# A change to a kernel

A Trainium2 kernel in Tile. Each change is traced through the code before it is run; then its result is given, and at the end why.

## The inputs

From the reference program:

~~~python
D_MODEL = 1024
BATCH = 1
SEQ = 1024
DEPTH = 2
CHUNK = 64
N_MIXERS = 2
N_S5 = (DEPTH + 1) // 2
N_GLA = DEPTH // 2
S5_GROUP = 16
S5_GROUPS = D_MODEL // S5_GROUP
S5_STATE = 64
DT_MIN = 1e-3
DT_MAX = 1e-1
GLA_HEADS = 4
GLA_QK = D_MODEL // 2
GLA_DK = GLA_QK // GLA_HEADS
GLA_DV = D_MODEL // GLA_HEADS
GLA_GATE_RANK = 16
GLA_GATE_TAU = 16.0
GLA_IN = 2 * GLA_QK + D_MODEL + GLA_GATE_RANK + D_MODEL
D_FF = 4 * D_MODEL
EPS = 1e-6
kernel_name = "chunk_causal_s5_gla_hybrid"
~~~

The reference program's inputs, by name, type and shape:

~~~text
x: float32 [1, 1024, 1024]
c: float32 [1, 1024]
w_ada: float32 [2, 1024, 6144]
b_ada: float32 [2, 6144]
norm_mix: float32 [2, 1024]
norm_mlp: float32 [2, 1024]
s5_a_re: float32 [1, 64, 64]
s5_a_im: float32 [1, 64, 64]
s5_log_dt: float32 [1, 64]
s5_b_re: float32 [1, 64, 64, 16]
s5_b_im: float32 [1, 64, 64, 16]
s5_c_re: float32 [1, 64, 16, 64]
s5_c_im: float32 [1, 64, 16, 64]
s5_d: float32 [1, 1024]
s5_w_glu: float32 [1, 1024, 2048]
gla_w_in: float32 [1, 1024, 3088]
gla_w_gate2: float32 [1, 16, 512]
gla_b_gate: float32 [1, 512]
gla_g_norm: float32 [1, 1024]
gla_w_out: float32 [1, 1024, 1024]
w_ff1: float32 [2, 1024, 4096]
w_ff2: float32 [2, 4096, 1024]
norm_final: float32 [1024]
~~~

## The kernel

This version passes the check below.

~~~python
import math
from contextlib import ExitStack
import concourse.bass as bass
import concourse.tile as tile
from concourse import mybir
from concourse.masks import make_identity
from concourse._compat import with_exitstack
F32 = mybir.dt.float32
F32R = mybir.dt.float32r
I32 = mybir.dt.int32
AF = mybir.ActivationFunctionType
ALU = mybir.AluOpType
PSUM = bass.MemoryType.PSUM
DRAM = bass.MemoryType.DRAM
P = 128
L = 1024
D = 1024
KT = D // P
NT = L // P
FF = 4096
TAU = 8
NWA = 5
WCOL = 1056
MAGIC = 12582912.0
EPS = 1e-6
PI = math.pi
TWO_PI = 6.283185
def _split12(v):
    m, e = math.frexp(v)
    return math.ldexp(round(math.ldexp(m, 12)), e - 12)
INV2PI = 1.0 / (2.0 * PI)
INV_A = _split12(INV2PI)
INV_B = _split12(INV2PI - INV_A)
INV_C = INV2PI - INV_A - INV_B
@with_exitstack
def trunk_kernel(ctx, tc, x, c, w_ada, b_ada, norm_mix, norm_mlp, s5_a_re, s5_a_im, s5_log_dt, s5_b_re, s5_b_im,
                 s5_c_re, s5_c_im, s5_d, s5_w_glu, gla_w_in, gla_w_gate2, gla_b_gate, gla_g_norm, gla_w_out,
                 w_ff1, w_ff2, norm_final, out, stop=None):
    nc = tc.nc
    V, S, G, T = nc.vector, nc.scalar, nc.gpsimd, nc.tensor
    cp = ctx.enter_context(tc.tile_pool(name="cp", bufs=1))
    dp = ctx.enter_context(tc.tile_pool(name="dp", bufs=1, space=DRAM))
    ps = ctx.enter_context(tc.tile_pool(name="ps", bufs=1, space=PSUM))
    wp = ctx.enter_context(tc.tile_pool(name="wp", bufs=1))
    def tt(out, a, b, op, e=None):
        (e or V).tensor_tensor(out=out, in0=a, in1=b, op=op)
    def stt(out, a, s, b, op0, op1):
        V.scalar_tensor_tensor(out=out, in0=a, scalar=s, in1=b, op0=op0, op1=op1)
    def ts(out, a, s1, op0, s2=None, op1=None, e=None):
        kw = {} if op1 is None else {"op1": op1}
        (e or V).tensor_scalar(out=out, in0=a, scalar1=s1, scalar2=s2, op0=op0, **kw)
    def act(out, a, f, **kw):
        S.activation(out=out, in_=a, func=f, **kw)
    def f32(ap):
        return ap.bitcast(F32)
    def bank(tag="mm"):
        return ps.tile([P, 512], F32, tag=tag, name=tag, bufs={"mm": 6, "tp": 2}[tag])
    def stg():
        return wp.tile([P, WCOL], F32, tag="stg", name="stg", bufs=3)
    def stage(src, view=None):
        t = stg()[:, :1024]
        nc.sync.dma_start(out=t if view is None else view(t), in_=src)
        return t
    wcount = [0]
    WB = [4]
    wcount = [0]
    WB = [4]
    def wsplit(src, view=None, n=1024, scale=None):
        if src is None:
            s = stg()
            for v, p in view:
                nc.sync.dma_start(out=v(s[:, :n]), in_=p)
            view = None
        else:
            s = stage(src, view)
        if scale is not None:
            tt(s, s, scale, ALU.mult)
        i = wcount[0] % (NWA + WB[0])
        wcount[0] += 1
        pool, nb = (pools["ww"], NWA) if i < NWA else (pools["mp"], WB[0])
        h = pool.tile([P, WCOL], F32R, tag="wh", name="wh", bufs=nb)
        l = pool.tile([P, WCOL], F32R, tag="wl", name="wl", bufs=nb)
        act(h[:, :n], s[:, :n], AF.Copy)
        tt(l[:, :n], s[:, :n], f32(h[:, :n]), ALU.subtract)
        return (h, l) if view is None else (view(h[:, :n]), view(l[:, :n]))
    def wk():
        return wp.tile([P, 1024], F32, tag="wk", name="wk", bufs=3)
    def row(src, tag="row", bufs=3):
        t = pools["ww"].tile([P, 1024], F32, tag=tag, name="row", bufs=bufs)
        nc.sync.dma_start(out=t, in_=src.to_broadcast([P, 1024]))
        return t
    ident = cp.tile([P, P], F32, name="ident")
    make_identity(nc, ident)
    def const(v, name):
        t = cp.tile([P, 1], F32, name=name)
        G.memset(t, v)
        return t
    k_half = cp.tile([P, 8], F32, name="k_half")
    G.memset(k_half, -0.5)
    k_pi2 = const(PI / 2, "k_pi2")
    def rstd_of(ss, n, r=None):
        r = r if r is not None else wp.tile(list(ss.shape), F32, tag="rs", name="rs", bufs=4)
        ts(r, ss, 1.0 / n, ALU.mult, EPS, ALU.add)
        tt(r, r, k_half[:, :ss.shape[1]], ALU.pow, G)
        return r
    def rms(xt, junk):
        ss = wp.tile([P, 1], F32, tag="ss", name="ss", bufs=4)
        act(junk, xt, AF.Square, accum_out=ss)
        return rstd_of(ss, D)
    modr = [[dp.tile([1, D], F32, name=f"mod{i}_{j}") for j in range(6)] for i in range(2)]
    crow = cp.tile([KT, P], F32, name="crow")
    nc.sync.dma_start(out=crow, in_=c.rearrange("o (k p) -> (o k) p", p=P))
    ct_ps = bank("tp")
    T.transpose(ct_ps[:, :KT], crow, ident[:KT, :KT])
    csil = cp.tile([P, KT], F32, name="csil")
    act(csil, ct_ps[:, :KT], AF.Silu)
    csb = cp.tile([P, KT, 32], F32, name="csb")
    V.tensor_copy(out=csb, in_=csil.unsqueeze(2).to_broadcast([P, KT, 32]))
    ones = cp.tile([P, 32], F32, name="ones")
    G.memset(ones, 1.0)
    def ada_dve(l, j):
        acc = pools["ww"].tile([P, 1024], F32, tag="nrow", name="adacc", bufs=1)
        for kt in range(KT):
            w = stage(w_ada[l, kt * P:(kt + 1) * P, 1024 * j:1024 * (j + 1)])
            if kt == 0:
                ts(acc, w, csil[:, 0:1], ALU.mult)
            else:
                stt(acc, w, csil[:, kt:kt + 1], acc, ALU.mult, ALU.add)
        bt = wk()[:32, :]
        nc.sync.dma_start(out=bt, in_=b_ada[l:l + 1, 1024 * j:1024 * (j + 1)].to_broadcast([32, 1024]))
        for q in range(2):
            pst = bank()
            T.matmul(pst[:32, :], ones, acc[:, 512 * q:512 * (q + 1)], start=True, stop=True)
            tt(bt[:, 512 * q:512 * q + 512], pst[:32, :], bt[:, 512 * q:512 * q + 512], ALU.add)
        nc.sync.dma_start(out=modr[l][j], in_=bt[0:1, :])
    def gscale(i, j, norm):
        g = row(modr[i][j])
        n = row(norm, tag="nrow", bufs=1)
        stt(g, g, 1.0, n, ALU.add, ALU.mult)
        return g
    def norm_T(xt, g, sh, evac):
        h = wk()
        r = rms(xt, h)
        stt(h, xt, r, g, ALU.mult, ALU.mult)
        tt(h, h, sh, ALU.add, G)
        for q in range(2):
            pt = bank("tp")
            for k in range(4):
                T.transpose(pt[:, P * k:P * k + P], h[:, P * (4 * q + k):P * (4 * q + k + 1)], ident)
            evac(q, pt.rearrange("p (k t) -> p k t", k=4))
    def hsplit(hd, ld, src):
        act(hd, src, AF.Copy)
        tt(ld, src, f32(hd), ALU.subtract)
    def mm3(pst, ah, al, bh, bl, first, last):
        T.matmul(pst, ah, bh, start=first, stop=False)
        T.matmul(pst, ah, bl, start=False, stop=False)
        T.matmul(pst, al, bh, start=False, stop=last)
    x0 = x[0].rearrange("(c t) d -> c t d", t=TAU)
    def big():
        return wp.tile([P, NT, D], F32, tag="big", name="big", bufs=1)
    xb = big()
    pools = {}
    def openp(name, side):
        pools[name] = tc.alloc_tile_pool(name=name, bufs=1, side=side, reuse_waits="tile")
        return pools[name]
    zp = openp("zp", "right")
    sp = openp("sp", "left")
    spb = openp("spb", "left")
    NG2 = 32
    NB = 3
    NU = 3
    prow = sp.tile([96, P], F32, name="prow")
    nc.sync.dma_start(out=prow[0:32, :], in_=s5_a_re[0].rearrange("(q r) p -> q (r p)", r=2))
    nc.sync.dma_start(out=prow[32:64, :], in_=s5_a_im[0].rearrange("(q r) p -> q (r p)", r=2))
    ldt = sp.tile([96, 2], F32, name="ldt")
    nc.sync.dma_start(out=ldt[64:96, :], in_=s5_log_dt[0:1, :].rearrange("o (q r) -> (o q) r", r=2))
    V.tensor_copy(out=prow[64:96, :].rearrange("q (r p) -> q r p", r=2),
                  in_=ldt[64:96, :].unsqueeze(2).to_broadcast([32, 2, 64]))
    drow = sp.tile([8, P], F32, name="drow")
    nc.sync.dma_start(out=drow, in_=s5_d[0:1, :].rearrange("o (b d) -> (o b) d", d=P))
    Eb = [spb.tile([P, 2, 4, 2, P], F32, name=f"Eb{i}") for i in range(NB)]
    bcs = []
    for i, (sb, sc) in enumerate(((s5_b_re, s5_c_re), (s5_b_im, s5_c_im))):
        e = Eb[i].rearrange("p a q r k -> p (a q r k)")
        cv = e[32:64, :].rearrange("q (h r p) -> q h r p", r=2, h=16)
        bcs.append((e[0:32, :].rearrange("q (x h) -> q h x", h=16), cv.rearrange("q h r p -> q h (r p)")))
        nc.sync.dma_start(out=e[0:32, :], in_=sb[0].rearrange("(q r) p h -> q (r p h)", r=2))
        for r in range(2):
            nc.sync.dma_start(out=cv[:, :, r, :], in_=sc[0].rearrange("(q r) h p -> q r h p", r=2)[:, r])
    arow = sp.tile([24, P], F32, name="arow")
    nc.sync.dma_start(out=arow[0:16, :], in_=b_ada[0:1, 0:2048].rearrange("o (b d) -> (o b) d", d=P))
    nc.sync.dma_start(out=arow[16:24, :], in_=norm_mix[0:1, :].rearrange("o (b d) -> (o b) d", d=P))
    ada_w = {}
    for kt in range(KT):
        for hf in range(2):
            n = 2 * kt + hf
            if n < 3:
                w = stg()[:, :1024]
            elif n < 12:
                w = zp.tile([P, 1024], F32, tag="pz", name="wada", bufs=9)
            elif n == 15:
                w = spb.tile([P, 2, 4, P], F32, tag="LBT", name="LBT", bufs=NB).rearrange("p i q k -> p (i q k)")
            else:
                w = spb.tile([P, 8, P], F32, tag="U", name="U", bufs=NU).rearrange("p g k -> p (g k)")
            nc.sync.dma_start(out=w, in_=w_ada[0, kt * P:(kt + 1) * P, 1024 * hf:1024 * (hf + 1)])
            ada_w[kt, hf] = w
        nc.sync.dma_start(out=xb[:, 7 - kt, :], in_=x0[:, kt, :])
    pt = bank("tp")
    T.transpose(pt[:, :96], prow, ident[:96, :96])
    par = sp.tile([P, 3, NG2], F32, name="par")
    act(par, pt[:, :96].rearrange("p (a q) -> p a q", a=3), AF.Copy)
    ar, ai, ld = par[:, 0, :], par[:, 1, :], par[:, 2, :]
    BT = sp.tile([P, NG2, 2, 16], F32, name="BT")
    CT = sp.tile([P, NG2, 2, 16], F32, name="CT")
    for i in range(2):
        for j, dst in enumerate((BT, CT)):
            pt = bank("tp")
            for h in range(16):
                T.transpose(pt[:, 32 * h:32 * h + 32], bcs[i][j][:, h],
                            ident[32 * j:32 * j + 32, 32 * j:32 * j + 32])
            act(dst[:, :, i, :], pt.rearrange("p (h q) -> p q h", h=16), AF.Copy)
    dexp = sp.tile([8, 2, 4, 32], F32, name="dexp")
    G.memset(dexp, 0.0)
    dcol = sp.tile([P, 2, 8], F32, name="dcol")
    pt = bank("tp")
    for r in range(2):
        V.tensor_copy(out=dexp[:, r, :, 0:16], in_=drow.rearrange("b (q r h) -> b q r h", q=4, r=2)[:, :, r, :])
        T.transpose(pt[:, 8 * r:8 * r + 8], dexp[:, r].rearrange("b q x -> b (q x)"), ident[:8, :8])
    act(dcol, pt[:, :16].rearrange("p (r b) -> p r b", r=2), AF.Copy)
    mask = sp.tile([P, 16], F32, name="mask")
    V.tensor_reduce(out=mask, in_=ident.rearrange("k (q x) -> k x q", q=4)[:, 0:16, :], op=ALU.add,
                    axis=mybir.AxisListType.X)
    kd = dp.tile([8, 32, 8, 240], F32, name="kd")
    zpad = sp.tile([32, 1, 112], F32, name="zpad")
    G.memset(zpad, 0.0)
    nc.sync.dma_start(out=kd.rearrange("b x g k -> (b x g) k").rearrange("(p r) k -> p r k", p=32)[:, :, 0:112], in_=zpad.to_broadcast([32, 64, 112]))
    abk = bank()
    for kt in range(KT):
        for i in range(4):
            T.matmul(abk[32 * i:32 * i + 32, :], csb[:, kt, :],
                     ada_w[kt, i // 2][:, 512 * (i % 2):512 * (i % 2) + 512], start=(kt == 0), stop=(kt == KT - 1))
    n_s = [0]
    def small(shape, dt=F32):
        n_s[0] += 1
        return sp.tile(shape, dt, name=f"s{n_s[0]}")
    def rnd(a):
        k = small(list(a.shape))
        ts(k, a, MAGIC, ALU.add)
        ts(k, k, MAGIC, ALU.subtract)
        return k
    def expo(v, shape):
        ts(v, v, -87.0, ALU.max, 88.0, ALU.min)
        n = small(shape)
        ts(n, v, 1.4426950408889634, ALU.mult)
        n = rnd(n)
        r = small(shape)
        stt(r, n, -0.693359375, v, ALU.mult, ALU.add)
        stt(r, n, 2.12194440e-4, r, ALU.mult, ALU.add)
        q = small(shape)
        ts(q, r, 1.0 / 5040, ALU.mult)
        for k in (720.0, 120.0, 24.0, 6.0, 2.0, 1.0):
            stt(q, q, 1.0 / k, r, ALU.add, ALU.mult)
        ts(n, n, 8388608.0, ALU.mult, 1065353216.0, ALU.add)
        ni = small(shape, I32)
        V.tensor_copy(out=ni, in_=n)
        p2 = f32(ni)
        e = small(shape)
        stt(e, q, 1.0, p2, ALU.add, ALU.mult)
        em = small(shape)
        tt(em, q, p2, ALU.mult)
        stt(em, p2, -1.0, em, ALU.add, ALU.add)
        return e, em
    sh1 = [P, NG2]
    dt, _ = expo(ld, sh1)
    vv = small([P, 2, NG2])
    tt(vv[:, 0, :], ar, dt, ALU.mult)
    ts(vv[:, 1, :], vv[:, 0, :], 8.0, ALU.mult)
    ph = small(sh1)
    tt(ph, ai, dt, ALU.mult)
    mags, ems = expo(vv, [P, 2, NG2])
    mag, mag8, em1 = mags[:, 0, :], mags[:, 1, :], ems[:, 0, :]
    pa = small(sh1, F32R)
    V.tensor_copy(out=pa, in_=ph)
    pb = small(sh1)
    tt(pb, ph, f32(pa), ALU.subtract)
    s1 = small(sh1)
    ts(s1, f32(pa), INV_A, ALU.mult)
    k = rnd(s1)
    tt(s1, s1, k, ALU.subtract)
    sm = small(sh1)
    ts(sm, pb, INV_B, ALU.mult)
    stt(sm, f32(pa), INV_C, sm, ALU.mult, ALU.add)
    stt(sm, pb, INV_A, sm, ALU.mult, ALU.add)
    stt(sm, f32(pa), INV_B, sm, ALU.mult, ALU.add)
    thi = small(sh1)
    tt(thi, s1, sm, ALU.add)
    ts(thi, thi, 768.0, ALU.add)
    ts(thi, thi, 768.0, ALU.subtract)
    tlo = small(sh1)
    tt(tlo, s1, thi, ALU.subtract)
    tt(tlo, tlo, sm, ALU.add)
    tsum = small(sh1)
    tt(tsum, thi, tlo, ALU.add)
    sn = small(sh1)
    act(sn, tsum, AF.Sin, scale=PI)
    ta = small(sh1)
    act(ta, tsum, AF.Abs)
    cn = small(sh1)
    act(cn, ta, AF.Sin, scale=-PI, bias=k_pi2)
    s2 = small(sh1)
    stt(s2, sn, 2.0, sn, ALU.mult, ALU.mult)
    sth = small(sh1)
    stt(sth, sn, 2.0, cn, ALU.mult, ALU.mult)
    cth = small(sh1)
    ts(cth, s2, -1.0, ALU.mult, 1.0, ALU.add)
    Lr = small([P, 9, NG2])
    Li = small([P, 9, NG2])
    G.memset(Lr[:, 0, :], 1.0)
    G.memset(Li[:, 0, :], 0.0)
    tt(Lr[:, 1, :], mag, cth, ALU.mult)
    tt(Li[:, 1, :], mag, sth, ALU.mult)
    nr = small(sh1)
    tt(nr, em1, cth, ALU.mult)
    tt(nr, nr, s2, ALU.subtract)
    ni = Li[:, 1, :]
    den = small(sh1)
    t1 = small(sh1)
    tt(den, ar, ar, ALU.mult)
    tt(t1, ai, ai, ALU.mult)
    tt(den, den, t1, ALU.add)
    rden = small(sh1)
    V.reciprocal(out=rden, in_=den)
    fr = small([P, 2, NG2])
    tt(fr[:, 0, :], nr, ar, ALU.mult)
    tt(t1, ni, ai, ALU.mult)
    tt(fr[:, 0, :], fr[:, 0, :], t1, ALU.add)
    tt(fr[:, 1, :], ni, ar, ALU.mult)
    tt(t1, nr, ai, ALU.mult)
    tt(fr[:, 1, :], fr[:, 1, :], t1, ALU.subtract)
    for i in range(2):
        tt(fr[:, i, :], fr[:, i, :], rden, ALU.mult)
    def tmp(tag="tmp"):
        return (spb if tag == "tmp" else sp).tile([P, 512], F32, tag=tag, name=tag, bufs=6 if tag == "tmp" else 3)
    def cmul(orr, oi, a_r, a_i, b_r, b_i, view, e=None, tag="tmp"):
        for o, p, q, op in ((orr, b_r, b_i, ALU.subtract), (oi, b_i, b_r, ALU.add)):
            t0, t1 = view(tmp(tag)), view(tmp(tag))
            tt(t0, a_r, p, ALU.mult, e)
            tt(t1, a_i, q, ALU.mult, e)
            tt(o, t0, t1, op, e)
    for lo, n in ((1, 1), (2, 2), (4, 4)):
        sh = [P, n, NG2]
        cmul(Lr[:, lo + 1:lo + 1 + n, :], Li[:, lo + 1:lo + 1 + n, :],
             Lr[:, lo:lo + 1, :].to_broadcast(sh), Li[:, lo:lo + 1, :].to_broadcast(sh),
             Lr[:, 1:1 + n, :], Li[:, 1:1 + n, :],
             lambda t: t[:, :n * NG2].rearrange("p (a q) -> p a q", a=n))
    Ln = small([P, 8, NG2])
    ts(Ln, Lr[:, 0:8, :], -1.0, ALU.mult)
    BB = sp.tile([P, NG2, 3, 16], F32, name="BB")
    fsh = [P, NG2, 16]
    cmul(BB[:, :, 0, :], BB[:, :, 1, :],
         fr[:, 0, :].unsqueeze(2).to_broadcast(fsh), fr[:, 1, :].unsqueeze(2).to_broadcast(fsh),
         BT[:, :, 0, :], BT[:, :, 1, :], lambda t: t.rearrange("p (q h) -> p q h", h=16))
    G.tensor_copy(out=BB[:, :, 2, :], in_=BB[:, :, 0, :])
    cF = small([P, 16])
    cC = small([P, 8])
    for i in range(16):
        G.memset(cF[:, i:i + 1], 8.0 * i)
    for i in range(8):
        G.memset(cC[:, i:i + 1], 128.0 * i)
    def phases(cc, n):
        sh = [P, NG2, n]
        a = small(sh)
        ccb = cc.unsqueeze(1).to_broadcast(sh)
        tt(a, thi.unsqueeze(2).to_broadcast(sh), ccb, ALU.mult)
        k = tmp()[:, :NG2 * n].rearrange("p (q n) -> p q n", n=n)
        ts(k, a, MAGIC, ALU.add)
        ts(k, k, MAGIC, ALU.subtract)
        tt(a, a, k, ALU.subtract)
        tt(k, tlo.unsqueeze(2).to_broadcast(sh), ccb, ALU.mult)
        tt(a, a, k, ALU.add)
        return a
    aF = phases(cF, 16)
    aC = phases(cC, 8)
    pt = bank("tp")
    T.transpose(pt[:, :24], arow, ident[:24, :24])
    acol = small([P, 24])
    act(acol, pt[:, :24], AF.Copy)
    mask8 = small([P, 8])
    V.tensor_reduce(out=mask8, in_=ident.rearrange("k (g h) -> k g h", g=8), op=ALU.add, axis=mybir.AxisListType.X)
    sel = small([P, 8, 16])
    V.tensor_reduce(out=sel[:, 0, :], in_=ident.rearrange("k (g h) -> k h g", g=8), op=ALU.add,
                    axis=mybir.AxisListType.X)
    V.tensor_copy(out=sel[:, 1:8, :], in_=sel[:, 0:1, :].to_broadcast([P, 7, 16]))
    mrow = tmp()
    act(mrow, abk, AF.Copy)
    pt = bank("tp")
    for k in range(4):
        T.transpose(pt[:, P * k:P * k + P], mrow[:, P * k:P * k + P], ident)
    mc = small([P, 2, 8])
    tt(mc.rearrange("p j (i k) -> p (j i) k", k=4), pt.rearrange("p (k i x) -> p i k x", k=4, x=32)[:, :, :, 0],
       acol[:, 0:16].rearrange("p (i k) -> p i k", k=4), ALU.add)
    stt(mc[:, 1, :], mc[:, 1, :], 1.0, acol[:, 16:24], ALU.add, ALU.mult)
    mx = small([P, 2, 8, 8])
    tt(mx, mc.unsqueeze(2).to_broadcast([P, 2, 8, 8]),
       mask8.unsqueeze(1).unsqueeze(3).to_broadcast([P, 2, 8, 8]), ALU.mult)
    pt = bank("tp")
    T.matmul(pt[:, 0:128], sel.rearrange("p t h -> p (t h)"), mx.rearrange("p i g b -> p (i g b)"), start=True,
             stop=True)
    gs = small([P, 2, 8, 8])
    act(gs.rearrange("p i g b -> p (i g b)"), pt[:, 0:128], AF.Copy)
    ss = small([P, 8])
    for t in range(TAU):
        act(wk(), xb[:, t, :], AF.Square, accum_out=ss[:, t:t + 1])
    rs = rstd_of(ss, D, small([P, 8]))
    for i in range(NB):
        G.memset(Eb[i], 0.0)
    rot = {}
    def rotation(b):
        sh = [P, 4, 8, 16]
        rt = zp.tile([P, 2, 512], F32, tag="pz", name="rot", bufs=9)
        a = tmp()
        a4 = a.rearrange("p (q c f) -> p q c f", q=4, c=8)
        tt(a4, aC[:, 4 * b:4 * b + 4, :].unsqueeze(3).to_broadcast(sh),
           aF[:, 4 * b:4 * b + 4, :].unsqueeze(2).to_broadcast(sh), ALU.add)
        k = tmp()
        ts(k, a, MAGIC, ALU.add)
        ts(k, k, MAGIC, ALU.subtract)
        tt(a, a, k, ALU.subtract)
        act(rt[:, 1, :], a, AF.Sin, scale=TWO_PI)
        act(rt[:, 0, :], a, AF.Abs)
        act(rt[:, 0, :], rt[:, 0, :], AF.Sin, scale=-TWO_PI, bias=k_pi2)
        rot[b] = rt
    zt, UU, LT, TB, XX = {}, {}, {}, {}, {}
    def feed(b):
        un = wk().rearrange("p (g k) -> p g k", g=8)
        tt(un.rearrange("c g (t h) -> c t g h", h=16),
           xb[:, :, P * b:P * b + P].rearrange("c t (g h) -> c t g h", h=16),
           rs.unsqueeze(2).unsqueeze(3).to_broadcast([P, 8, 8, 16]), ALU.mult, G)
        U = spb.tile([P, 8, P], F32, tag="U", name="U", bufs=NU)
        for hf in range(2):
            pt = bank("tp")
            for g in range(4):
                g8 = 4 * hf + g
                T.transpose(pt[:, P * g:P * g + P], un[:, g8, :], ident)
            for g in range(4):
                g8 = 4 * hf + g
                act(U[:, g8, :], pt[:, P * g:P * g + P], AF.Identity,
                    scale=gs[:, 1, g8, b:b + 1], bias=gs[:, 0, g8, b:b + 1])
        UU[b] = U
    def tables(b):
        q0 = 4 * b
        qs = slice(q0, q0 + 4)
        sh = [P, 4, 8, 16]
        E = stg()[:, :1024].rearrange("p (i q k) -> p i q k", i=2, q=4)
        v4 = lambda t: t.rearrange("p (q k h) -> p q k h", q=4, k=8)
        Lq = [t[:, 0:8, qs].rearrange("p k q -> p q k").unsqueeze(3).to_broadcast(sh) for t in (Lr, Li, Ln)]
        Rq = [t[:, 1:9, qs].rearrange("p k q -> p q k").unsqueeze(3).to_broadcast(sh) for t in (Lr, Li)]
        Cq = [CT[:, qs, i, :].unsqueeze(2).to_broadcast(sh) for i in range(2)]
        Bq = [BB[:, qs, i, :].unsqueeze(2).to_broadcast(sh) for i in range(2)]
        t = [tmp() for _ in range(4)]
        for tx, a_, b_ in ((t[0], Cq[0], Lq[0]), (t[1], Cq[1], Lq[1]), (t[2], Cq[1], Lq[2]), (t[3], Cq[0], Lq[1])):
            tt(v4(tx), a_, b_, ALU.mult)
        Ef = E.rearrange("p i q k -> p i (q k)")
        tt(Ef[:, 0, :], t[0], t[1], ALU.subtract, G)
        tt(Ef[:, 1, :], t[2], t[3], ALU.subtract, G)
        eb = Eb[b % NB]
        for r in range(2):
            rr = slice(64 * r, 64 * r + 64)
            act(eb[rr, :, :, r, :], E[rr], AF.Copy)
        LB = stg()[:, :1024].rearrange("p (i q k) -> p i q k", i=2, q=4)
        LBf = LB.rearrange("p i q (k h) -> p i q k h", k=8)
        cmul(LBf[:, 0], LBf[:, 1], Bq[0], Bq[1], Rq[0], Rq[1], v4, G, 'tmpg')
        LBT = spb.tile([P, 2, 4, P], F32, tag="LBT", name="LBT", bufs=NB)
        for i in range(2):
            pt = bank("tp")
            for q in range(4):
                T.transpose(pt[:, P * q:P * q + P], LB[:, i, q, :], ident)
            act(LBT[:, i].rearrange("p q k -> p (q k)"), pt, AF.Copy)
        Kp = bank("tp")
        for q in range(4):
            for i in range(2):
                T.matmul(Kp[32 * q:32 * q + 32, 0:256], BB[:, q0 + q, i:i + 2, :].rearrange("p i h -> p (i h)"),
                         eb[:, i, q].rearrange("p r k -> p (r k)"), start=(i == 0), stop=(i == 1))
        Kv = Kp[:, 0:256].rearrange("p (r k) -> p r k", r=2)
        Ks = sp.tile([P, 2, P], F32, tag="Ks", name="Ks", bufs=2)
        act(Ks[:, :, 16:], Kv[:, :, 16:], AF.Copy)
        for r in range(2):
            stt(Ks[:, r, 0:16], mask, dcol[:, r, b:b + 1], Kv[:, r, 0:16], ALU.mult, ALU.add)
        for r in range(2):
            nc.sync.dma_start(out=kd[b].rearrange("x (q r) k -> r q x k", r=2)[r, :, :, 112:240], in_=Ks[:, r, :])
        Tb = spb.tile([P, 8, P], F32, tag="Tb", name="Tb", bufs=NB)
        k0 = kd[b, 0:16, :, 0:P]
        nc.sync.dma_start(out=Tb, in_=bass.AP(k0.tensor, k0.offset, [[16, TAU]] + [list(v) for v in k0.ap]))
        LT[b], TB[b] = LBT, Tb
    def states(b):
        U, LBT = UU[b], LT[b]
        qs = slice(4 * b, 4 * b + 4)
        Sp = [bank(), bank()]
        for q in range(4):
            for i in range(2):
                for r in range(2):
                    T.matmul(Sp[i][64 * r:64 * r + 64, P * q:P * q + P], LBT[:, i, q, 64 * r:64 * r + 64],
                             U[:, 2 * q + r, :], start=True, stop=True)
        cs_, sn_ = rot[b][:, 0, :], rot[b][:, 1, :]
        W = spb.tile([P, 2, 512], F32, tag="W", name="W", bufs=1)
        t = [tmp() for _ in range(4)]
        tt(t[0], Sp[0], cs_, ALU.mult)
        tt(t[1], Sp[1], sn_, ALU.mult)
        tt(t[2], Sp[1], cs_, ALU.mult)
        tt(t[3], Sp[0], sn_, ALU.mult)
        tt(W[:, 0, :], t[0], t[1], ALU.add)
        tt(W[:, 1, :], t[2], t[3], ALU.subtract)
        R8 = spb.tile([P, 4, P], F32, tag="R8", name="R8", bufs=1)
        act(R8, mag8[:, qs].unsqueeze(2).to_broadcast([P, 4, P]), AF.Copy)
        G.memset(R8[:, :, 0:1], 0.0)
        for i in range(2):
            V.tensor_tensor_scan(out=W[:, i, :], data0=R8.rearrange("p q c -> p (q c)"), data1=W[:, i, :],
                                 initial=0.0, op0=ALU.mult, op1=ALU.add)
        X = spb.tile([P, 2, 4, P], F32, tag="X", name="X", bufs=2)
        G.memset(X[:, :, :, 0:1], 0.0)
        vc = lambda a: a.rearrange("p (q c) -> p q c", q=4)[:, :, 0:127]
        t = [tmp() for _ in range(4)]
        tt(t[0], W[:, 0, :], cs_, ALU.mult)
        tt(t[1], W[:, 1, :], sn_, ALU.mult)
        tt(t[2], W[:, 1, :], cs_, ALU.mult)
        tt(t[3], W[:, 0, :], sn_, ALU.mult)
        tt(X[:, 0, :, 1:], vc(t[0]), vc(t[1]), ALU.subtract)
        tt(X[:, 1, :, 1:], vc(t[2]), vc(t[3]), ALU.add)
        XX[b] = X
    def output(b):
        U, Tb, X, eb = UU[b], TB[b], XX[b], Eb[b % NB]
        Yp = [bank(), bank()]
        for q in range(4):
            y = Yp[q // 2][:, 256 * (q % 2):256 * (q % 2) + 256]
            for r in range(2):
                T.matmul(y[:, P * r:P * r + P], U[:, 2 * q + r, :], Tb[:, 2 * q + r, :],
                         start=(q % 2 == 0 and r == 0), stop=False)
            for i in range(2):
                T.matmul(y, X[:, i, q, :], eb[:, i, q].rearrange("p r k -> p (r k)"), start=False,
                         stop=(q % 2 == 1 and i == 1))
        z = zp.tile([P, 8, P], F32, tag="pz", name="z", bufs=9)
        zv = z.rearrange("c t (m g h) -> c m g t h", m=2, h=16)
        for m in range(2):
            act(zv[:, m], Yp[m].rearrange("c (g t h) -> c g t h", g=4, t=8), AF.Gelu_apprx_tanh)
        zt[b] = z
    feed(0)
    tables(0)
    rotation(0)
    feed(1)
    tables(1)
    for b in range(1, 8):
        rotation(b)
    for b in range(9):
        if b < 8:
            states(b)
        if b > 0:
            output(b - 1)
        if b + 2 < 8:
            feed(b + 2)
            tables(b + 2)
    if stop == "z":
        for b in range(8):
            nc.sync.dma_start(out=out[0].rearrange("(c t) d -> c t d", t=8)[:, :, P * b:P * b + P], in_=zt[b])
        spb.release()
        sp.release()
        zp.release()
        return
    spb.release()
    sp.release()
    openp("ww", "left")
    hp = openp("hp", "left")
    def hT():
        return [[hp.tile([P, 4, KT, P], F32R, tag="hT", name="hT", bufs=4) for _ in range(2)] for _ in range(2)]
    zT = hT()
    def ztrans(t):
        for q in range(2):
            pt = bank("tp")
            for k in range(4):
                T.transpose(pt[:, P * k:P * k + P], zt[4 * q + k][:, t, :], ident)
            hsplit(zT[t // 4][0][:, t % 4, 4 * q:4 * q + 4, :], zT[t // 4][1][:, t % 4, 4 * q:4 * q + 4, :],
                   pt.rearrange("p (k t) -> p k t", k=4))
    def wset(src):
        w = []
        for k2 in range(4):
            w.append(wsplit(src[2 * k2 * P:(2 * k2 + 2) * P].rearrange("(k p) n -> p k n", p=P),
                            lambda a: a.rearrange("p (k n) -> p k n", k=2)))
        return [(w[kt // 2][0][:, kt % 2, :], w[kt // 2][1][:, kt % 2, :]) for kt in range(KT)]
    def tok_mm(pst, hT_, t, w, cs=slice(None)):
        hh, hl = (hT_[t // 4][i][:, t % 4] for i in range(2))
        for kt in range(KT):
            mm3(pst, hh[:, kt, :], hl[:, kt, :], w[kt][0][:, cs], w[kt][1][:, cs], kt == 0, kt == KT - 1)
    xs = [[dp.tile([P, D], F32, name=f"xs{i}_{t}") for t in range(NT)] for i in (0, 2)]
    xs1 = dp.tile([L, D], F32, name="xs1")
    def put(hT_, t):
        def evac(q, src):
            ks = slice(4 * q, 4 * q + 4)
            hsplit(hT_[t // 4][0][:, t % 4, ks, :], hT_[t // 4][1][:, t % 4, ks, :], src)
        return evac
    def put_natural(hT_, t):
        def evac(q, src):
            ks = slice(4 * q, 4 * q + 4)
            for hf in range(2):
                v = [hT_[hf][i].rearrange("p T k (c t) -> p t k T c", t=TAU)[:, t, ks] for i in range(2)]
                hsplit(v[0], v[1], src[:, :, 64 * hf:64 * hf + 64].rearrange("p k (T c) -> p k T c", c=16))
        return evac
    hM = None
    for j in range(4):
        if j == 0:
            ztrans(0)
            ztrans(1)
        wg = []
        for k2 in range(4):
            src = s5_w_glu[0, 2 * k2 * P:(2 * k2 + 2) * P, :].rearrange("(k p) (v n) -> p k v n", p=P, v=2)
            h, l = wsplit(None, [(lambda a, k=k: a.rearrange("p (k v n) -> p k v n", k=2, v=2)[:, k],
                                  src[:, k, :, 256 * j:256 * j + 256]) for k in range(2)])
            wg += [(h[:, 512 * k:512 * k + 512], l[:, 512 * k:512 * k + 512]) for k in range(2)]
        if j == 0:
            ada_dve(0, 2)
            gt1 = row(modr[0][2])
        js = slice(256 * j, 256 * j + 256)
        for t in range(NT):
            pst = bank()
            tok_mm(pst, zT, t, wg)
            if j == 0 and t + 2 < NT:
                ztrans(t + 2)
            sg = pools["ww"].tile([P, 256], F32, tag="sg", name="sg", bufs=3)
            act(sg, pst[:, 256:], AF.Sigmoid)
            tt(sg, pst[:, 0:256], sg, ALU.mult)
            tt(sg, sg, gt1[:, js], ALU.mult)
            xv = xb[:, 7 - t, :]
            tt(xv[:, js], xv[:, js], sg, ALU.add)
            if j == 3:
                if stop == "xa0":
                    nc.sync.dma_start(out=out[0].rearrange("(c t) d -> c t d", t=TAU)[:, t, :], in_=xv)
                    continue
                nc.sync.dma_start(out=xs[0][t], in_=xv)
                hM = hM or hT()
                norm_T(xv, g2, sh2, put(hM, t))
        if j == 0:
            zp.release()
            openp("mp", "right")
        if j < 3:
            ada_dve(0, 3 + j)
        if j == 2:
            g2 = gscale(0, 4, norm_mlp[0:1, :])
            sh2 = row(modr[0][3])
    pools["mp"].release()
    if stop == "xa0":
        hp.release()
        pools["ww"].release()
        return
    NF = 2
    NFB = FF // (NF * P)
    def mlp(i, hT_, extra, finish):
        mp = openp("mp", "right")
        WB[0] = 2
        gt2 = None
        acc = big()
        for fb in range(NFB):
            w1 = [wsplit(w_ff1[i].rearrange("(k p) f -> p k f", p=P)[:, :, P * f:P * f + P],
                         lambda a: a.rearrange("p (k f) -> p k f", k=KT)) for f in range(NF * fb, NF * fb + NF)]
            a2 = [[mp.tile([P, L], F32R, tag=n, name=n, bufs=NF) for n in ("a2h", "a2l")] for f in range(NF)]
            order = [(f, hf) for hf in range(2) for f in range(NF)] if fb == 0 else \
                    [(f, hf) for f in range(NF) for hf in range(2)]
            for f, hf in order:
                ah, al = a2[f]
                pst = bank()
                for kt in range(KT):
                    mm3(pst, w1[f][0][:, kt, :], w1[f][1][:, kt, :], hT_[hf][0][:, :, kt, :],
                        hT_[hf][1][:, :, kt, :], kt == 0, kt == KT - 1)
                sq = mp.tile([P, 512], F32, tag="sq", name="sq", bufs=2)
                act(sq, pst, AF.Relu)
                stt(sq, pst, 0.0, sq, ALU.max, ALU.mult)
                hs = slice(512 * hf, 512 * hf + 512)
                act(ah[:, hs], sq, AF.Copy)
                tt(al[:, hs], sq, f32(ah[:, hs]), ALU.subtract)
            last = fb == NFB - 1
            w2 = [wsplit(w_ff2[i, P * f:P * f + P, :], scale=gt2 if last else None)
                  for f in range(NF * fb, NF * fb + NF)]
            extra(fb)
            for t in range(NT):
                tsl = slice(P * t, P * t + P)
                for dh in range(2):
                    ds_ = slice(512 * dh, 512 * dh + 512)
                    pst = bank()
                    for f in range(NF):
                        mm3(pst, a2[f][0][:, tsl], a2[f][1][:, tsl], w2[f][0][:, ds_], w2[f][1][:, ds_],
                            f == 0, f == NF - 1)
                    if fb == 0:
                        act(acc[:, t, ds_], pst, AF.Copy)
                    else:
                        tt(acc[:, t, ds_], pst, acc[:, t, ds_], ALU.add)
                if last:
                    finish(t, acc[:, t, :])
            if fb == NFB - 2:
                gt2 = row(modr[i][5])
                for t in range(NT):
                    xr = wk()
                    nc.sync.dma_start(out=xr, in_=xs[i][t])
                    tt(acc[:, t, :], acc[:, t, :], gt2, ALU.mult, G)
                    tt(acc[:, t, :], acc[:, t, :], xr, ALU.add)
        mp.release()
    hG = []
    rows1 = {}
    def ex0(fb):
        if fb % 2 and fb < 12:
            ada_dve(1, fb // 2)
        if fb == NFB - 1:
            rows1["g"] = gscale(1, 1, norm_mix[1:2, :])
            rows1["s"] = row(modr[1][0])
    def fin0(t, xv):
        if stop == "xb0":
            nc.sync.dma_start(out=out[0].rearrange("(c t) d -> c t d", t=TAU)[:, t, :], in_=xv)
            return
        nc.sync.dma_start(out=xs1.rearrange("(c t) d -> c t d", t=TAU)[:, t, :], in_=xv)
        if not hG:
            hG.append(hT())
        norm_T(xv, rows1["g"], rows1["s"], put_natural(hG[0], t))
    mlp(0, hM, ex0, fin0)
    if stop == "xb0":
        hp.release()
        pools["ww"].release()
        return
    hG = hG[0]
    mp = openp("mp", "right")
    NH = 4
    qT = mp.tile([P, NH, L], F32, name="qT")
    m1 = cp.tile([P, P], F32, name="m1")
    G.memset(m1, 1.0)
    G.affine_select(out=m1, in_=m1, compare_op=ALU.is_gt, fill=0.0, base=0, pattern=[[-1, P]], channel_multiplier=1)
    G.memset(m1[64:128, 0:64], 0.0)
    ind = cp.tile([P, 2], F32, name="ind")
    G.memset(ind, 0.0)
    G.memset(ind[0:64, 0:1], 1.0)
    G.memset(ind[64:128, 1:2], 1.0)
    w2a = cp.tile([17, 512], F32, name="w2a")
    nc.sync.dma_start(out=w2a[0:16, :], in_=gla_w_gate2[0])
    nc.sync.dma_start(out=w2a[16:17, :], in_=gla_b_gate[0:1, :])
    w_in = gla_w_in[0]
    WB[0] = 0
    wq = []
    def qweights(f):
        wq.append(wsplit(w_in.rearrange("(k p) f -> p k f", p=P)[:, :, P * f:P * f + P],
                         lambda a: a.rearrange("p (k f) -> p k f", k=KT)))
    def queries(f, hf, th=None):
        w = wq[f]
        n = 512 if th is None else 256
        pst = bank()
        for kt in range(KT):
            hv = [hG[hf][i][:, :, kt, :] for i in range(2)]
            qo = qT[:, f, 512 * hf:512 * hf + 512]
            if th is not None:
                hv = [v.rearrange("p T (c t) -> p T c t", t=TAU)[:, :, :, 4 * th:4 * th + 4] for v in hv]
                qo = qo.rearrange("p (c t) -> p c t", t=TAU)[:, :, 4 * th:4 * th + 4]
            mm3(pst[:, :n], w[0][:, kt, :], w[1][:, kt, :], hv[0], hv[1], kt == 0, kt == KT - 1)
        act(qo, pst[:, :n] if th is None else pst[:, :n].rearrange("p (c t) -> p c t", t=4), AF.Copy,
            scale=float(P) ** -0.5)
    for f in range(3):
        qweights(f)
    for th in range(2):
        for f in range(3):
            for hf in range(2):
                queries(f, hf, th)
    vo = big()
    for j in range(2):
        w = wset(w_in[:, 1024 + 512 * j:1536 + 512 * j])
        for t in range(NT):
            pst = bank()
            tok_mm(pst, hG, t, w)
            act(vo[:, t, 512 * j:512 * j + 512], pst, AF.Copy)
    wkk = []
    for k2 in range(4):
        parts = []
        for j in range(2):
            for o, n, c0 in ((0, 256, 512 + 256 * j), (256, 8, 2048 + 8 * j)):
                parts.append((lambda a, o=o, n=n, j=j: a.rearrange("p (k m) -> p k m", k=2)[:, :, 264 * j + o:264 * j + o + n],
                              w_in[2 * k2 * P:2 * k2 * P + 2 * P, c0:c0 + n].rearrange("(k p) n -> p k n", p=P)))
        h, l = wsplit(None, parts, 1056)
        wkk += [(h[:, 528 * k:528 * k + 528], l[:, 528 * k:528 * k + 528]) for k in range(2)]
    qweights(3)
    gn = row(gla_g_norm[0:1, :])
    kz = [mp.tile([P, 2, 512], F32, name=f"kz{i}") for i in range(2)]
    for i in range(2):
        G.memset(kz[i], 0.0)
    kcs = pools["ww"].tile([P, 1024], F32, tag="nrow", name="kcs", bufs=1)
    decs = {}
    def keys(t):
        kc = kcs[:, 512 * (t % 2):512 * (t % 2) + 512]
        gl = mp.tile([P, 16], F32, tag="gl", name="gl", bufs=2)
        for j in range(2):
            pst = bank()
            tok_mm(pst[:, 0:264], hG, t, wkk, slice(264 * j, 264 * j + 264))
            act(gl[:, 8 * j:8 * j + 8], pst[:, 256:264], AF.Copy)
            act(kc[:, 256 * j:256 * j + 256], pst[:, 0:256], AF.Copy)
        pt = bank("tp")
        T.transpose(pt[:16, :P], gl, ident)
        gT = mp.tile([17, P], F32, tag="gT", name="gT", bufs=2)
        G.memset(gT, 1.0)
        act(gT[0:16, :], pt[:16, :P], AF.Copy)
        zp_ = bank("tp")
        T.matmul(zp_, gT, w2a, start=True, stop=True)
        e1 = wk()[:, :512]
        act(e1, zp_, AF.Abs)
        act(e1, e1, AF.Exp, scale=-1.0)
        act(e1, e1, AF.Ln, bias=1.0)
        stt(e1, zp_, 0.0, e1, ALU.min, ALU.subtract)
        rp = bank("tp")
        T.matmul(rp, m1, e1, start=True, stop=True)
        ge = bank("tp")
        for h in range(NH):
            T.matmul(ge[:, 2 * h:2 * h + 2], e1[:, P * h:P * h + P], ind, start=True, stop=True)
        ek = wk()[:, :512]
        act(ek, rp, AF.Exp, scale=1.0 / 16.0)
        dec = mp.tile([P, NH, 2], F32, tag="dec", name="dec", bufs=3)
        act(dec, ge[:, 0:8].rearrange("p (h c) -> p h c", h=NH), AF.Exp, scale=1.0 / 16.0)
        decs[t] = dec
        for c2 in range(2):
            cr = slice(64 * c2, 64 * c2 + 64)
            tt(kz[t % 2][cr, c2, :], kc[cr, :], ek[cr, :], ALU.mult)
    Ss = [None]
    def attend(t):
        kzt, dec = kz[t % 2], decs[t]
        op = [bank(), bank()]
        for c2 in range(2):
            S_new = mp.tile([P, NH, 256], F32, tag="S", name="S", bufs=2)
            for hp2 in range(2):
                kvp = bank()
                for hh in range(2):
                    h = 2 * hp2 + hh
                    T.matmul(kvp[:, 256 * hh:256 * hh + 256], kzt[:, c2, P * h:P * h + P],
                             vo[:, t, 256 * h:256 * h + 256], start=True, stop=True)
                for hh in range(2):
                    h = 2 * hp2 + hh
                    if Ss[0] is None:
                        act(S_new[:, h, :], kvp[:, 256 * hh:256 * hh + 256], AF.Copy)
                    else:
                        stt(S_new[:, h, :], Ss[0][:, h, :], dec[:, h, c2:c2 + 1],
                            kvp[:, 256 * hh:256 * hh + 256], ALU.mult, ALU.add)
            n0 = P * t + 64 * c2
            for h in range(NH):
                T.matmul(op[h // 2][64 * c2:64 * c2 + 64, 256 * (h % 2):256 * (h % 2) + 256],
                         qT[:, h, n0:n0 + 64], S_new[:, h, :], start=True, stop=True)
            Ss[0] = S_new
        ssq = wp.tile([P, NH], F32, tag="ss4", name="ss4", bufs=2)
        for h in range(NH):
            o_h = op[h // 2][:, 256 * (h % 2):256 * (h % 2) + 256]
            act(pools["ww"].tile([P, 256], F32, tag="sg", name="sg", bufs=3), o_h, AF.Square, accum_out=ssq[:, h:h + 1])
        rsh = rstd_of(ssq, 256)
        for h in range(NH):
            hs = slice(256 * h, 256 * h + 256)
            stt(vo[:, t, hs], op[h // 2][:, 256 * (h % 2):256 * (h % 2) + 256], rsh[:, h:h + 1], gn[:, hs],
                ALU.mult, ALU.mult)
    for t in range(NT + 1):
        if t < NT:
            keys(t)
        if t == 0:
            for hf in range(2):
                queries(3, hf)
        if t > 0:
            attend(t - 1)
    for j in range(2):
        w = wset(w_in[:, 2064 + 512 * j:2576 + 512 * j])
        js = slice(512 * j, 512 * j + 512)
        for t in range(NT):
            pst = bank()
            tok_mm(pst, hG, t, w)
            sr = wk()[:, :512]
            act(sr, pst, AF.Silu)
            tt(vo[:, t, js], vo[:, t, js], sr, ALU.mult)
    if stop == "o":
        for t in range(NT):
            nc.sync.dma_start(out=out[0, P * t:P * t + P, :], in_=vo[:, t, :])
        mp.release()
        hp.release()
        pools["ww"].release()
        return
    oT = hT()
    for t in range(NT):
        for q in range(2):
            pt = bank("tp")
            for k in range(4):
                T.transpose(pt[:, P * k:P * k + P], vo[:, t, P * (4 * q + k):P * (4 * q + k + 1)], ident)
            put(oT, t)(q, pt.rearrange("p (k t) -> p k t", k=4))
    gt1 = row(modr[1][2])
    g2 = gscale(1, 4, norm_mlp[1:2, :])
    sh2 = row(modr[1][3])
    xa = big()
    hM = None
    for j in range(2):
        w = wset(gla_w_out[0][:, 512 * j:512 * j + 512])
        js = slice(512 * j, 512 * j + 512)
        for t in range(NT):
            pst = bank()
            tok_mm(pst, oT, t, w)
            xr = wk()
            nc.sync.dma_start(out=xr[:, 0:512], in_=xs1[P * t:P * t + P, js])
            tt(xa[:, t, js], pst, gt1[:, js], ALU.mult)
            tt(xa[:, t, js], xa[:, t, js], xr[:, 0:512], ALU.add)
            if j == 1:
                if stop == "xa1":
                    nc.sync.dma_start(out=out[0, P * t:P * t + P, :], in_=xa[:, t, :])
                    continue
                nc.sync.dma_start(out=xs[1][t], in_=xa[:, t, :])
                hM = hM or hT()
                norm_T(xa[:, t, :], g2, sh2, put(hM, t))
    mp.release()
    if stop == "xa1":
        hp.release()
        pools["ww"].release()
        return
    rowf = {}
    def ex1(fb):
        if fb == NFB - 1:
            rowf["n"] = row(norm_final.unsqueeze(0))
    def fin1(t, xv):
        o = wk()
        r = rms(xv, o)
        stt(o, xv, r, rowf["n"], ALU.mult, ALU.mult)
        nc.sync.dma_start(out=out[0, P * t:P * t + P, :], in_=o)
    mlp(1, hM, ex1, fin1)
    hp.release()
    pools["ww"].release()
_INS = ['x', 'c', 'w_ada', 'b_ada', 'norm_mix', 'norm_mlp', 's5_a_re', 's5_a_im', 's5_log_dt', 's5_b_re', 's5_b_im',
        's5_c_re', 's5_c_im', 's5_d', 's5_w_glu', 'gla_w_in', 'gla_w_gate2', 'gla_b_gate', 'gla_g_norm', 'gla_w_out',
        'w_ff1', 'w_ff2', 'norm_final']
_OUTS = [((1, 1024, 1024), 'float32')]
def kernel(**inputs):
    import numpy as _np
    import concourse.bacc as _bacc
    import concourse.tile as _tile
    from concourse import mybir as _mybir
    from concourse.bass_utils import run_bass_kernel_spmd as _run
    nc = _bacc.Bacc("TRN2", target_bir_lowering=False, num_devices=1, dynamic_dma_scratch_size=1024)
    arrays, args = {}, []
    for name in _INS:
        a = _np.ascontiguousarray(inputs[name])
        if a.dtype.kind in "iu":
            a = a.astype(_np.int64)
        arrays[f"in_{name}_dram"] = a
        args.append(nc.dram_tensor(f"in_{name}_dram", a.shape, _mybir.dt.from_np(a.dtype), kind="ExternalInput").ap())
    for i, (shape, dtype) in enumerate(_OUTS):
        dt = _mybir.dt.from_np(_np.dtype(dtype))
        args.append(nc.dram_tensor(f"out_{i}_dram", shape, dt, kind="ExternalOutput").ap())
    with _tile.TileContext(nc, schedule_with_timeline_sim=True) as tc:
        trunk_kernel(tc, *args)
    r = _run(nc, [arrays], core_ids=[0])
    got = tuple(r.results[0][f"out_{i}_dram"] for i in range(len(_OUTS)))
    return got[0]
~~~

## The check

Each version is built for the chip and then run in the instruction-level simulator with its race detector on. The run must end, and the outputs must be finite and agree with the reference within bounds. A version can fail by a data race, a semaphore race, a deadlock, NaN or inf, wrong values, a read of memory that it has not written, or a refusal by the build. The simulator fills memory that was never written with NaN and refuses most reads of bytes that still belong to an earlier tile. Tile gives a tile its slot at its first write; tiles of one tag take their slots in the order in which the code first writes them, while other ready work may be reordered; a deadlock over slots is found when the kernel is built.

## Change 1, to the kernel above

~~~diff
--- before.py
+++ after.py
@@ -219,6 +219,8 @@
                 T.transpose(pt[:, 32 * h:32 * h + 32], bcs[i][j][:, h],
                             ident[32 * j:32 * j + 32, 32 * j:32 * j + 32])
             act(dst[:, :, i, :], pt.rearrange("p (h q) -> p q h", h=16), AF.Copy)
+    for e in Eb:
+        G.memset(e, 0.0)
     dexp = sp.tile([8, 2, 4, 32], F32, name="dexp")
     G.memset(dexp, 0.0)
     dcol = sp.tile([P, 2, 8], F32, name="dcol")
@@ -361,6 +363,16 @@
          fr[:, 0, :].unsqueeze(2).to_broadcast(fsh), fr[:, 1, :].unsqueeze(2).to_broadcast(fsh),
          BT[:, :, 0, :], BT[:, :, 1, :], lambda t: t.rearrange("p (q h) -> p q h", h=16))
     G.tensor_copy(out=BB[:, :, 2, :], in_=BB[:, :, 0, :])
+    pt = bank("tp")
+    T.transpose(pt[:, :24], arow, ident[:24, :24])
+    acol = small([P, 24])
+    act(acol, pt[:, :24], AF.Copy)
+    mask8 = small([P, 8])
+    V.tensor_reduce(out=mask8, in_=ident.rearrange("k (g h) -> k g h", g=8), op=ALU.add, axis=mybir.AxisListType.X)
+    sel = small([P, 8, 16])
+    V.tensor_reduce(out=sel[:, 0, :], in_=ident.rearrange("k (g h) -> k h g", g=8), op=ALU.add,
+                    axis=mybir.AxisListType.X)
+    V.tensor_copy(out=sel[:, 1:8, :], in_=sel[:, 0:1, :].to_broadcast([P, 7, 16]))
     cF = small([P, 16])
     cC = small([P, 8])
     for i in range(16):
@@ -381,39 +393,6 @@
         return a
     aF = phases(cF, 16)
     aC = phases(cC, 8)
-    pt = bank("tp")
-    T.transpose(pt[:, :24], arow, ident[:24, :24])
-    acol = small([P, 24])
-    act(acol, pt[:, :24], AF.Copy)
-    mask8 = small([P, 8])
-    V.tensor_reduce(out=mask8, in_=ident.rearrange("k (g h) -> k g h", g=8), op=ALU.add, axis=mybir.AxisListType.X)
-    sel = small([P, 8, 16])
-    V.tensor_reduce(out=sel[:, 0, :], in_=ident.rearrange("k (g h) -> k h g", g=8), op=ALU.add,
-                    axis=mybir.AxisListType.X)
-    V.tensor_copy(out=sel[:, 1:8, :], in_=sel[:, 0:1, :].to_broadcast([P, 7, 16]))
-    mrow = tmp()
-    act(mrow, abk, AF.Copy)
-    pt = bank("tp")
-    for k in range(4):
-        T.transpose(pt[:, P * k:P * k + P], mrow[:, P * k:P * k + P], ident)
-    mc = small([P, 2, 8])
-    tt(mc.rearrange("p j (i k) -> p (j i) k", k=4), pt.rearrange("p (k i x) -> p i k x", k=4, x=32)[:, :, :, 0],
-       acol[:, 0:16].rearrange("p (i k) -> p i k", k=4), ALU.add)
-    stt(mc[:, 1, :], mc[:, 1, :], 1.0, acol[:, 16:24], ALU.add, ALU.mult)
-    mx = small([P, 2, 8, 8])
-    tt(mx, mc.unsqueeze(2).to_broadcast([P, 2, 8, 8]),
-       mask8.unsqueeze(1).unsqueeze(3).to_broadcast([P, 2, 8, 8]), ALU.mult)
-    pt = bank("tp")
-    T.matmul(pt[:, 0:128], sel.rearrange("p t h -> p (t h)"), mx.rearrange("p i g b -> p (i g b)"), start=True,
-             stop=True)
-    gs = small([P, 2, 8, 8])
-    act(gs.rearrange("p i g b -> p (i g b)"), pt[:, 0:128], AF.Copy)
-    ss = small([P, 8])
-    for t in range(TAU):
-        act(wk(), xb[:, t, :], AF.Square, accum_out=ss[:, t:t + 1])
-    rs = rstd_of(ss, D, small([P, 8]))
-    for i in range(NB):
-        G.memset(Eb[i], 0.0)
     rot = {}
     def rotation(b):
         sh = [P, 4, 8, 16]
@@ -447,16 +426,13 @@
                 act(U[:, g8, :], pt[:, P * g:P * g + P], AF.Identity,
                     scale=gs[:, 1, g8, b:b + 1], bias=gs[:, 0, g8, b:b + 1])
         UU[b] = U
-    def tables(b):
-        q0 = 4 * b
-        qs = slice(q0, q0 + 4)
+    v4 = lambda t: t.rearrange("p (q k h) -> p q k h", q=4, k=8)
+    def tab_e(b):
+        qs = slice(4 * b, 4 * b + 4)
         sh = [P, 4, 8, 16]
         E = stg()[:, :1024].rearrange("p (i q k) -> p i q k", i=2, q=4)
-        v4 = lambda t: t.rearrange("p (q k h) -> p q k h", q=4, k=8)
         Lq = [t[:, 0:8, qs].rearrange("p k q -> p q k").unsqueeze(3).to_broadcast(sh) for t in (Lr, Li, Ln)]
-        Rq = [t[:, 1:9, qs].rearrange("p k q -> p q k").unsqueeze(3).to_broadcast(sh) for t in (Lr, Li)]
         Cq = [CT[:, qs, i, :].unsqueeze(2).to_broadcast(sh) for i in range(2)]
-        Bq = [BB[:, qs, i, :].unsqueeze(2).to_broadcast(sh) for i in range(2)]
         t = [tmp() for _ in range(4)]
         for tx, a_, b_ in ((t[0], Cq[0], Lq[0]), (t[1], Cq[1], Lq[1]), (t[2], Cq[1], Lq[2]), (t[3], Cq[0], Lq[1])):
             tt(v4(tx), a_, b_, ALU.mult)
@@ -467,6 +443,11 @@
         for r in range(2):
             rr = slice(64 * r, 64 * r + 64)
             act(eb[rr, :, :, r, :], E[rr], AF.Copy)
+    def tab_lb(b):
+        qs = slice(4 * b, 4 * b + 4)
+        sh = [P, 4, 8, 16]
+        Rq = [t[:, 1:9, qs].rearrange("p k q -> p q k").unsqueeze(3).to_broadcast(sh) for t in (Lr, Li)]
+        Bq = [BB[:, qs, i, :].unsqueeze(2).to_broadcast(sh) for i in range(2)]
         LB = stg()[:, :1024].rearrange("p (i q k) -> p i q k", i=2, q=4)
         LBf = LB.rearrange("p i q (k h) -> p i q k h", k=8)
         cmul(LBf[:, 0], LBf[:, 1], Bq[0], Bq[1], Rq[0], Rq[1], v4, G, 'tmpg')
@@ -476,6 +457,10 @@
             for q in range(4):
                 T.transpose(pt[:, P * q:P * q + P], LB[:, i, q, :], ident)
             act(LBT[:, i].rearrange("p q k -> p (q k)"), pt, AF.Copy)
+        LT[b] = LBT
+    def tab_k(b):
+        q0 = 4 * b
+        eb = Eb[b % NB]
         Kp = bank("tp")
         for q in range(4):
             for i in range(2):
@@ -491,7 +476,7 @@
         Tb = spb.tile([P, 8, P], F32, tag="Tb", name="Tb", bufs=NB)
         k0 = kd[b, 0:16, :, 0:P]
         nc.sync.dma_start(out=Tb, in_=bass.AP(k0.tensor, k0.offset, [[16, TAU]] + [list(v) for v in k0.ap]))
-        LT[b], TB[b] = LBT, Tb
+        TB[b] = Tb
     def states(b):
         U, LBT = UU[b], LT[b]
         qs = slice(4 * b, 4 * b + 4)
@@ -543,13 +528,50 @@
         for m in range(2):
             act(zv[:, m], Yp[m].rearrange("c (g t h) -> c g t h", g=4, t=8), AF.Gelu_apprx_tanh)
         zt[b] = z
-    feed(0)
-    tables(0)
-    rotation(0)
-    feed(1)
-    tables(1)
-    for b in range(1, 8):
-        rotation(b)
+    ss = small([P, 8])
+    def squares(ts_):
+        for t in ts_:
+            act(wk(), xb[:, t, :], AF.Square, accum_out=ss[:, t:t + 1])
+    with tc.manual_schedule(engines={mybir.EngineType.DVE, mybir.EngineType.Activation, mybir.EngineType.Pool}):
+        tab_e(0)
+        rotation(0)
+        tab_lb(0)
+        tab_e(1)
+        rotation(1)
+        squares((7, 6, 5))
+        rotation(2)
+        tab_k(0)
+        tab_lb(1)
+        squares((4,))
+        rotation(3)
+        rotation(4)
+        tab_k(1)
+        squares((3, 2))
+        rotation(5)
+        rotation(6)
+        squares((1,))
+        rotation(7)
+        mrow = tmp()
+        act(mrow, abk, AF.Copy)
+        pt = bank("tp")
+        for k in range(4):
+            T.transpose(pt[:, P * k:P * k + P], mrow[:, P * k:P * k + P], ident)
+        mc = small([P, 2, 8])
+        tt(mc.rearrange("p j (i k) -> p (j i) k", k=4), pt.rearrange("p (k i x) -> p i k x", k=4, x=32)[:, :, :, 0],
+           acol[:, 0:16].rearrange("p (i k) -> p i k", k=4), ALU.add)
+        stt(mc[:, 1, :], mc[:, 1, :], 1.0, acol[:, 16:24], ALU.add, ALU.mult)
+        mx = small([P, 2, 8, 8])
+        tt(mx, mc.unsqueeze(2).to_broadcast([P, 2, 8, 8]),
+           mask8.unsqueeze(1).unsqueeze(3).to_broadcast([P, 2, 8, 8]), ALU.mult)
+        pt = bank("tp")
+        T.matmul(pt[:, 0:128], sel.rearrange("p t h -> p (t h)"), mx.rearrange("p i g b -> p (i g b)"), start=True,
+                 stop=True)
+        gs = small([P, 2, 8, 8])
+        act(gs.rearrange("p i g b -> p (i g b)"), pt[:, 0:128], AF.Copy)
+        squares((0,))
+        rs = rstd_of(ss, D, small([P, 8]))
+        feed(0)
+        feed(1)
     for b in range(9):
         if b < 8:
             states(b)
@@ -557,7 +579,9 @@
             output(b - 1)
         if b + 2 < 8:
             feed(b + 2)
-            tables(b + 2)
+            tab_e(b + 2)
+            tab_lb(b + 2)
+            tab_k(b + 2)
     if stop == "z":
         for b in range(8):
             nc.sync.dma_start(out=out[0].rearrange("(c t) d -> c t d", t=8)[:, :, P * b:P * b + P], in_=zt[b])
~~~

### Trace

**Step 1. The diff in order.**
- Hunk 1: the `Eb` memsets (GpSimd) move up to just after the `BT`/`CT` transposes.
- Hunk 2: `acol`, `mask8`, `sel` and one "tp" bank move ahead of `cF`/`phases`.
- Hunk 3: their old copies go, with the `mrow`, `mc`, `mx`, `gs`, `ss`, `rs` block and the old memsets.
- Hunks 4 to 7: `tables` is cut into `tab_e` (tags stg, tmp, and `Eb`), `tab_lb` (stg, tmpg, LBT, tp) and `tab_k` (tp, Ks, Tb, DRAM `kd`). `v4` moves outside.
- Hunk 8: `squares` is added. A `tc.manual_schedule` block over DVE, Activation and Pool holds the prologue in a new order: tables, rotations and squares first, then `gs`, `rs`, `feed(0)`, `feed(1)`.
- Hunk 9: the main loop calls the three parts in turn.

**Step 2. Do the early memsets destroy live data?** `Eb[0]` and `Eb[1]` first hold the raw B and C rows in partitions 0 to 63, loaded by DMA and viewed through `bcs`. The only readers are `T.transpose(..., bcs[i][j][:, h], ...)`, for i=0,1 and j=0,1. All 64 are written in the code before `for e in Eb: G.memset(e, 0.0)`. Tile records a write after read on each. `Eb[2]` has no earlier content. The next writer is `act(eb[rr, :, :, r, :], E[rr], AF.Copy)`, on the diagonal blocks; the off-diagonal zeros come from the memset, which is earlier in code for all three buffers. The data is dead when it is cleared.

**Step 3. Names and first writers.** Does any split function read a name it lost?
- `tab_e(b)`: `qs`, `sh`, `E`, `Lq`, `Cq`, `t`, then the unchanged `Ef` and `eb = Eb[b % NB]`. All are defined.
- `tab_lb(b)`: `qs`, `sh`, `Rq`, `Bq` are rebuilt; `v4` is the outer lambda, now above; `LT[b] = LBT` replaces half of the tuple.
- `tab_k(b)`: `q0` and `eb` are set; `mask`, `dcol`, `kd`, `BB` are older; `TB[b] = Tb` is stored.
- `feed` closes over `gs` and `rs`. They are assigned inside the block before `feed(0)` is called, so the closure resolves.
- `acol`, `mask8`, `sel` are written in hunk 2 from `arow` and `ident`, ahead of `mc` and `mx`.

The moved reads all have a writer under the same name.

**Step 4. Are all columns of `ss` written?** The calls give 7,6,5; 4; 3,2; 1; 0: eight distinct columns. `rs = rstd_of(ss, D, ...)` follows `squares((0,))`. The input comes by `out=xb[:, 7 - kt, :]`, so column 7 arrives first and 0 last, which matches the order. No column is left NaN.

**Step 5. Can the fixed ACT, DVE and Pool order close a cycle over slots?** Slots are granted in the code's order, and the block presumably fixes the three engines in that same order. A cycle would then need a tag whose live tiles in code order exceed its bufs. Each tag is counted.
- pz, 9: nine `wada` tiles for n=3..11. `rot[0]` takes the slot of n=3, freed by the kt=1 matmuls; `rot[7]` takes n=10, freed by kt=5. Those matmuls need only DMA data and `csb`, nothing from the block. `z` for b=0 is the ninth after eight rotations and takes n=11, kt=5. `z` for b=1 takes `rot[0]`, last read in `states(0)`, which is earlier in code.
- stg, 3: n=0,1,2, then E0, LB0, E1, LB1. E0 waits for the kt=0 matmul, E1 for n=2 (kt=1); LB1 takes E0's slot, released by `act(eb...)` in `tab_e(0)`. All of these come earlier in the code.
- LBT, 3: n=15, LBT0, LBT1; LBT2 in loop trip 0 takes n=15, read by kt=7, which `mrow` has already required.
- U, 3: n=12,13,14, then U0 and U1 in the block and U2 in trip 0; U3 in trip 1 follows `output(0)`, the last reader of U0.

No tag here makes an earlier instruction need a later one.

**Step 6. The short-lived tags.** tmp has 6: `tab_e` holds four, `rotation` two, and `mrow` one until its four transposes; each group dies before the sixth successor. tmpg has 3: `cmul` takes two, then two more after the first pair is combined on Pool. wk has 3: each square's junk dies at once, and `un` in `feed` dies with its transposes. Ks has 2: the third is in trip 0, after the DMAs out of Ks0.

**Step 7. PSUM.** `abk` keeps one of six "mm" banks until `act(mrow, abk, AF.Copy)`. No "mm" bank is requested between its matmuls and that copy, since `states(0)` is later. For "tp" with 2, the order is arow, LBT0 twice, Kp0, LBT1 twice, Kp1, mrow, the gs matmul, then four in the feeds. Each is evacuated in code before the second successor is written. Could the gs matmul, with `start=True`, clear bits another open group needs? It has its own whole bank, and the mrow transposes accumulate nothing. The Trainium skill's PSUM page confines the clear to one bank and the quadrants written. `Kp` still runs i=0 then i=1 on each quadrant.

**Step 8. PE is left out of the block's engine set.** Can it be placed so that it blocks? It may pick ready work, such as the `tab_lb(0)` transposes ahead of late `abk` matmuls. `tab_lb(0)` on ACT follows `rotation(0)`, which needs the kt=1 matmuls. Those depend on loads in `nc.sync` order, and loads into stg, pz, U and LBT take fresh slots. PE therefore always has a path forward.

**Step 9. Reuse of `Eb`, Tb and `kd`.** In trip b=1, `output(0)` reads `Eb[0]`, then `tab_e(3)` writes `Eb[0]`; Tile orders the pair. Tb3 follows the same `output(0)`. For `kd`, the zero fill of 0:112 and the `Ks` stores to 112:240 precede the windowed load in code. The last window ends at 7·16+127 = 239, inside 240. This remains one DRAM tile with semaphore-tracked accesses.

**Step 10. Space and legality.** No tile is added; `ss`, `gs`, `mc`, `mx` keep their shapes and pool. Operands are unchanged: Pool handles only SBUF in `tab_lb`, `tab_e`, `feed` and the memsets. `manual_schedule` and its handling of instructions outside the block are not printed, which leaves some uncertainty.

**Step 11. Weighing.** Arithmetic and operands are the same; only order moves. The riskiest new access is `rotation(0)` writing a pz slot before `mrow` has proved every ada matmul done; the per-tile release by the kt=1 matmuls closes it. The early `Eb` memset is closed by the tracked transposes. The forecast is a pass, with leftover risk in the scheduling block.

Verdict before the run: it passes the check (chance of passing: 88 in 100).

### Result

The version passed the check.

## Why change 1 passed

A near version read memory that it had not written, or went out of bounds:

~~~text
RuntimeError: Attempt to read data for sbuf tensor Eb0_115 (id: 17) accessed memory that's partially uninitialized
~~~

From that version to this one:

~~~diff
--- before.py
+++ after.py
@@ -220,4 +220,6 @@
                             ident[32 * j:32 * j + 32, 32 * j:32 * j + 32])
             act(dst[:, :, i, :], pt.rearrange("p (h q) -> p q h", h=16), AF.Copy)
+    for e in Eb:
+        G.memset(e, 0.0)
     dexp = sp.tile([8, 2, 4, 32], F32, name="dexp")
     G.memset(dexp, 0.0)
~~~

The easiest place to break is the zero fill of `Eb`. The diff removes `G.memset(Eb[i], 0.0)` along with the old prologue block. `tab_e` copies only the diagonal: partitions 0 to 63 at r=0 and 64 to 127 at r=1, by `act(eb[rr, :, :, r, :], E[rr], AF.Copy)`. `tab_k` then feeds whole blocks, `eb[:, i, q]`, to the Kp matmul, and `output` does the same.

The added `for e in Eb: G.memset(e, 0.0)` writes the other half. It stands after the last transposes that read the raw B and C rows through `bcs`, and before `tab_e(0)`; Tile orders both pairs from the tracked accesses.

The near version differs by these two lines alone. In its `Eb0`, partitions 64 to 127 at r=0 were never written, which fits "partially uninitialized". The reader is likely the first Kp matmul in `tab_k(0)`; the message names only the tensor. Partitions 0 to 63 at r=1 would have held stale B and C rows, which count as written, so that half draws no such message.

The deciding rule comes from the check and the message: every byte that a matmul such as Kp's reads must have been written. The near version on a chip: not run.

The trace in hindsight. Step 2 decided it: the 64 transposes (2 × 2 × 16) precede the memset in code, and the off-diagonal zeros have no other writer. Step 11 ranks the `pz` slot as riskiest and `Eb` second, while the near run shows `Eb` as the place that did break; its closing line for `Eb` still holds.

Step 5's "presumably fixes the three engines in that same order" and step 10's remark on `manual_schedule` rest on code not printed. The pass settles for this build that the block makes no slot cycle. The recount of nine `wada` tiles, the ninth `z` slot and window end 239 agrees.

To carry over. When a prologue is split and reordered, check that a zero fill it contained still stands after the last reader of the buffer's earlier contents and before the first partial write whose consumer reads the whole tile.
